# A change to a kernel

A Trainium2 kernel in Tile. Each change is traced through the code before it is run; then its result is given, and at the end why.

## The inputs

From the reference program:

~~~python
D_MODEL = 2048
BATCH = 1
SEQ = 256
DEPTH = 1
N_MEM = 256
HG_HEADS = 16
HG_KDIM = 128
HG_VDIM = 128
D_HG = HG_HEADS * HG_KDIM
D_HG_V = HG_HEADS * HG_VDIM
M2_HEADS = 32
M2_HEADDIM = 64
D_M2 = M2_HEADS * M2_HEADDIM
M2_GROUPS = 8
M2_DSTATE = 128
M2_CONV = 4
D_XBC = D_M2 + 2 * M2_GROUPS * M2_DSTATE
CHUNK = 64
XA_HEADS = 4
XA_HEADDIM = D_MODEL // XA_HEADS
D_FF = 5632
FFN_CONV = 3
NORM_EPS = 1e-6
M2_NORM_EPS = 1e-5
LB_FLOOR = 1e-30
IN_SPLITS = (D_HG, D_HG, D_HG_V, D_HG_V, D_M2, D_XBC, M2_HEADS, D_MODEL, D_MODEL)
N_IN = D_HG + D_HG + D_HG_V + D_HG_V + D_M2 + D_XBC + M2_HEADS + D_MODEL + D_MODEL
kernel_name = "hybrid_hgrn2_mamba2_gated_xattn_convglu"
_drawn_inputs = setup_inputs
def setup_inputs(seed: int = 0) -> dict:
    key = jax.random.key(seed)
    ks = jax.random.split(key, 32)
    L = DEPTH
    f32 = jnp.float32
    def nrm(k, shape, scale):
        return jax.random.normal(k, shape, f32) * scale
    dt0 = jnp.exp(jax.random.uniform(ks[8], (L, M2_HEADS), f32) * (math.log(0.1) - math.log(0.001))
                  + math.log(0.001))
    return {
        "x": nrm(ks[0], (BATCH, SEQ, D_MODEL), 1.0),
        "mem": nrm(ks[1], (BATCH, N_MEM, D_MODEL), 1.0),
        "mix_norm_g": 1.0 + nrm(ks[2], (L, D_MODEL), 0.02),
        "w_in": nrm(ks[3], (L, D_MODEL, N_IN), D_MODEL ** -0.5),
        "hg_lb_logits": 1.0 + nrm(ks[4], (L, D_HG), 0.3),
        "hg_norm_g": 1.0 + nrm(ks[5], (L, D_HG_V), 0.02),
        "m2_conv_w": nrm(ks[6], (L, M2_CONV, D_XBC), M2_CONV ** -0.5),
        "m2_conv_b": nrm(ks[7], (L, D_XBC), 0.02),
        "m2_dt_bias": dt0 + jnp.log(-jnp.expm1(-dt0)),
        "m2_A_log": jnp.log(jax.random.uniform(ks[9], (L, M2_HEADS), f32, 1.0, 16.0)),
        "m2_D": 1.0 + nrm(ks[10], (L, M2_HEADS), 0.1),
        "m2_norm_g": 1.0 + nrm(ks[11], (L, D_M2), 0.02),
        "w_branch_hg": nrm(ks[12], (L, D_HG_V, D_MODEL), D_HG_V ** -0.5),
        "w_branch_m2": nrm(ks[13], (L, D_M2, D_MODEL), D_M2 ** -0.5),
        "w_out": nrm(ks[14], (L, D_MODEL, D_MODEL), D_MODEL ** -0.5),
        "mem_norm_g": 1.0 + nrm(ks[15], (D_MODEL,), 0.02),
        "xa_norm_g": 1.0 + nrm(ks[16], (L, D_MODEL), 0.02),
        "xa_wq": nrm(ks[17], (L, D_MODEL, D_MODEL), D_MODEL ** -0.5),
        "xa_wkv": nrm(ks[18], (L, D_MODEL, 2 * D_MODEL), D_MODEL ** -0.5),
        "xa_wo": nrm(ks[19], (L, D_MODEL, D_MODEL), D_MODEL ** -0.5),
        "ffn_norm_g": 1.0 + nrm(ks[20], (L, D_MODEL), 0.02),
        "ffn_w_up": nrm(ks[21], (L, D_MODEL, 2 * D_FF), D_MODEL ** -0.5),
        "ffn_conv_w": nrm(ks[22], (L, FFN_CONV, D_FF), FFN_CONV ** -0.5),
        "ffn_conv_b": nrm(ks[23], (L, D_FF), 0.02),
        "ffn_w_down": nrm(ks[24], (L, D_FF, D_MODEL), D_FF ** -0.5),
        "final_norm_g": 1.0 + nrm(ks[25], (D_MODEL,), 0.02),
    }
def setup_inputs(seed=0):
    import zlib
    import numpy as np
    out = dict(_drawn_inputs(seed))
    spreads = {}
    factors = {'hg_norm_g': 5.746,
     'm2_conv_b': 4.096,
     'm2_norm_g': 6.069,
     'mem_norm_g': 8.0,
     'xa_norm_g': 8.0,
     'ffn_norm_g': 4.325,
     'ffn_conv_b': 6.233,
     'final_norm_g': 2.725}
    for name, (base, spread) in spreads.items():
        noise = np.random.default_rng([zlib.crc32(name.encode()), seed]).standard_normal(out[name].shape)
        drawn = base * np.exp(spread * noise) if base else spread * noise
        out[name] = __import__('jax').numpy.asarray(drawn.astype(out[name].dtype))
    for name, factor in factors.items():
        out[name] = (out[name] * factor).astype(out[name].dtype)
    return out
~~~

## The kernel

This version passes the check below. Parts that the changes do not touch are left out, as marked.

~~~python
from contextlib import ExitStack
import numpy as np
import concourse.bass as bass
import concourse.tile as tile
from concourse import mybir
from concourse._compat import with_exitstack
F32 = mybir.dt.float32
F32R = mybir.dt.float32r
I32 = mybir.dt.int32
U8 = mybir.dt.uint8
AF = mybir.ActivationFunctionType
ALU = mybir.AluOpType
AX = mybir.AxisListType
PSUM = bass.MemoryType.PSUM
DRAM = bass.MemoryType.DRAM
P = 128
T = 256
D = 2048
KD = D // P
FF = 5632
KF = FF // P
HEADS = 16
GROUPS = 8
EPS = 1e-6
M2_EPS = 1e-5
LN2 = 0.6931471805599453
LEVELS = (1, 2, 4, 8, 16, 32, 64)
PCOLS = {}
# ... lines 29 to 34 left out
NPAR = _off
SMALL = 5
B = 32
NS = 6
NST = 7
def down_steps(half):
    rest = list(range(NST, KF // 2))
    if half:
        rest = rest[-4:] + rest[:-4]
    steps = []
    for s, ordinary in enumerate((3, 2, 1, 2, 1, 1, 1) if half else (2, 2, 2, 2, 2, 2, 1)):
        steps += [(False, rest.pop(0)) for _ in range(ordinary)] + [(True, s)]
    return steps + [(False, k) for k in rest]
MASKW = SMALL * B
CONSTW = P + T + P + B
@with_exitstack
def hybrid_trunk(ctx, tc, xT, memT, par, cst, msk, w_k0, w_ka, w_va, w_hg, w_hv, w_hog, w_ghg, w_bhg, w_dt,
                 w_z, w_m2, w_gm2, w_bm2, w_out, w_q, w_o, w_up, w_dn, fin_g, outT):
    nc = tc.nc
    V, S, G, PE = nc.vector, nc.scalar, nc.gpsimd, nc.tensor
    cp = ctx.enter_context(tc.tile_pool(name="cp", bufs=1))
    dp = ctx.enter_context(tc.tile_pool(name="dp", bufs=1, space=DRAM))
    big = ctx.enter_context(tc.tile_pool(name="big", bufs=1))
    wp = ctx.enter_context(tc.tile_pool(name="wp", bufs=3))
    pj = ctx.enter_context(tc.tile_pool(name="pj", bufs=4, space=PSUM))
    pl = ctx.enter_context(tc.tile_pool(name="pl", bufs=2, space=PSUM))
    pm_ = ctx.enter_context(tc.tile_pool(name="pmisc", bufs=2, space=PSUM))
    pin = []
    def mm(*args, **kwargs):
        ins = PE.matmul(*args, **kwargs)
        if pin:
            tc.keep_in_program_order(ins)
    order = [w_ka[n] for n in range(KD - NS)]
    order += [w_hv[0, i] for i in range(4)] + [w_hog[0, i] for i in range(4)]
    for h in range(1, HEADS, 2):
        order += [w_hg[h - 1 + i // 2, i % 2] for i in range(4)]
        q = h // 4 + 1
        tok = w_ghg[h % 4 // 2] if q == HEADS // 4 else w_hog[q] if h % 4 == 1 else w_hv[q]
        order += [tok[i] for i in range(4)]
    order += [w_dt[0]] + [w_z[0, i] for i in range(4)] + [w_m2[0, i] for i in range(4)]
    for c in range(4):
        order += [w_ghg[c, i] for i in range(4) if c >= 2] + [w_bhg[c, i] for i in range(4)]
    for g in range(1, GROUPS):
        order += [w_z[g // 2, i] for i in range(4) if g % 2 == 0] + [w_m2[g, i] for i in range(4)]
    NF = 2
    order += [w_gm2[c, i] for c in range(NF) for i in range(4)]
    for c in range(4):
        order += [w_bm2[c, i] for i in range(4)]
        if c + NF < 4:
            order += [w_gm2[c + NF, i] for i in range(4)]
    order += [w_out[n] for n in range(KD)]
    order += [w_q[n] for n in range(KD)]
# ... lines 87 to 92 left out
    AHEAD = 2
    WB = 5
    ready = []
    state = {"issued": 0, "used": 0}
    def halves(w, c, d, table=None):
        raw, cols, parts = w
        half = (cols // 256) * 128
        a, b = (0, half) if c < half else (half, cols)
        if c == a:
            hi = wp.tile([P, 1024], F32R, name="hi", bufs=WB)
            lo = wp.tile([P, 1024], F32R, name="lo", bufs=WB)
            parts.append((a, b, hi, lo))
        _, _, hi, lo = parts[-1]
        if table:
            with tc.tile_critical():
                nc.scalar.preload_act_table_set(table)
                S.copy(out=hi[:, c - a:d - a], in_=raw[:, c:d])
        else:
            S.copy(out=hi[:, c - a:d - a], in_=raw[:, c:d])
        V.tensor_tensor(out=lo[:, c - a:d - a], in0=raw[:, c:d],
                        in1=hi[:, c - a:d - a].bitcast(F32), op=ALU.subtract)
    def fetch(pool=wp, name="raw", bufs=3):
        src = order[state["issued"]]
        state["issued"] += 1
        w = (pool.tile([P, 2048], F32, name=name, bufs=bufs), src.shape[1], [])
        return src, w
    def issue():
# ... lines 120 to 123 left out
        if seven:
            ready.append(seven_forms(w[0]))
            return
        half = (cols // 256) * 128
        last = state["issued"] == len(order) - KF // 2 + 2
        halves(w, 0, half, "natural_log_exp_and_others" if last else None)
        halves(w, half, cols)
        ready.append(w[2])
    def seven_forms(raw):
        b11, b22, b12, b21 = [raw[:, 512 * i:512 * (i + 1)] for i in range(4)]
        forms = []
        def both(c, d):
            hi = wp.tile([P, 1024], F32R, name="hi", bufs=WB)
            lo = wp.tile([P, 1024], F32R, name="lo", bufs=WB)
            S.copy(out=hi[:, 0:d - c], in_=raw[:, c:d])
            V.tensor_tensor(out=lo[:, 0:d - c], in0=raw[:, c:d], in1=hi[:, 0:d - c].bitcast(F32),
                            op=ALU.subtract)
            forms.extend((hi[:, i:i + 512], lo[:, i:i + 512]) for i in range(0, d - c, 512))
# ... lines 142 to 151 left out
    def step():
        pin.append(True)
        for gen in list(background):
            if next(gen, False) is False:
                background.remove(gen)
        pin.pop()
    def drain():
        while background:
            step()
    def pause(n):
        for _ in range(n):
            yield True
    def prefetch(ahead):
        while state["issued"] < min(state["used"] + ahead, len(order)):
            issue()
    def weights():
        step()
        prefetch(1 + AHEAD)
        state["used"] += 1
        parts = ready.pop(0)
        return parts if state["used"] - 1 in sums else viewer(parts)
    def viewer(parts):
        def view(j, width):
            for a, b, hi, lo in parts:
                if a <= j * width < b:
                    o = j * width - a
                    return hi[:, o:o + width], lo[:, o:o + width]
        return view
# ... lines 180 to 192 left out
    def mm_run(ps, w, items, first, last, low_first=False):
        hl_run(ps, [(*w(j, P), hl) for j, hl in items], first, last, low_first)
    def project(hl):
        w = weights()
        ps = pj.tile([P, 512], F32, name="proj")
        mm_run(ps, w, [(k, hl[:, k, :]) for k in range(KD)], True, True, state["used"] % 2 == 0)
        return ps
    def project_tok(hl):
        ps = [pj.tile([P, 512], F32, name="proj") for _ in range(2)]
        for i in range(4):
            w = weights()
            for j in range(4):
                k = 4 * i + j
                wh, wl = w(j, 512)
                for g in range(2):
                    x1 = hl[:, k, g * P:(g + 1) * P]
                    x2 = hl[:, k, T + g * P:T + (g + 1) * P]
                    mm(ps[g], lhsT=x1, rhs=wh, start=(k == 0), stop=False)
                    mm(ps[g], lhsT=x1, rhs=wl, start=False, stop=False)
                    mm(ps[g], lhsT=x2, rhs=wh, start=False, stop=(k == KD - 1))
        return ps
    def join(pool, ps, out):
        tmp = pool.tile([P, T], F32, name="jt", bufs=2)
        S.copy(out=tmp, in_=ps[:, T:2 * T])
        V.tensor_tensor(out=out, in0=ps[:, 0:T], in1=tmp, op=ALU.add)
    def join_add(pool, ps, res, out):
        tmp = pool.tile([P, T], F32, name="jt", bufs=2)
        V.tensor_tensor(out=out, in0=ps[:, 0:T], in1=res, op=ALU.add)
        S.copy(out=tmp, in_=ps[:, T:2 * T])
        V.tensor_tensor(out=out, in0=out, in1=tmp, op=ALU.add)
    def split_scaled(dst, src, g):
        S.activation(out=dst[:, 0:T], in_=src, func=AF.Copy, scale=g)
        V.scalar_tensor_tensor(out=dst[:, T:2 * T], in0=src, scalar=g, in1=dst[:, 0:T].bitcast(F32),
                               op0=ALU.mult, op1=ALU.subtract)
    def split(dst, src):
        S.copy(out=dst[..., 0:T], in_=src)
        V.tensor_tensor(out=dst[..., T:2 * T], in0=src, in1=dst[..., 0:T].bitcast(F32), op=ALU.subtract)
    def rsqrt(out, ps, scale, eps_t):
        S.activation(out=out, in_=ps, func=AF.Ln, bias=eps_t, scale=scale)
        S.activation(out=out, in_=out, func=AF.Exp, scale=-0.5)
    def sumsq(pool, acc, src, first):
        if first:
            S.activation(out=acc, in_=src, func=AF.Square)
        else:
            sq = pool.tile([P, T], F32, name="sq", bufs=2)
            S.activation(out=sq, in_=src, func=AF.Square)
            V.tensor_tensor(out=acc, in0=acc, in1=sq, op=ALU.add)
    def row_rsqrt(pool, out, acc):
        ps = pm_.tile([P, 512], F32, name="misc")
        mm(ps[:, 0:T], lhsT=ones, rhs=acc, start=True, stop=True)
        rsqrt(out, ps[:, 0:T], 1.0 / D, eps_t)
    def col_rsqrt(out, acc):
        ps = pm_.tile([P, 512], F32, name="misc")
        for g in range(2):
            mm(ps[:, g:g + 1], lhsT=acc[:, g * P:(g + 1) * P], rhs=ones[:, 0:1],
                      start=True, stop=True)
        rsqrt(out, ps[:, 0:2], 1.0 / D, eps_t)
    s1 = big.tile([P, KD, 512], F32R, name="s1")
    s2 = big.tile([P, KD, 512], F32R, name="s2")
    par_t = cp.tile([P, NPAR], F32, name="par_t")
    cst_t = cp.tile([P, CONSTW], F32, name="cst_t")
    msk_t = cp.tile([P, MASKW], U8, name="msk_t")
    ones = cp.tile([P, P], F32, name="ones")
    eps_t = cp.tile([P, 1], F32, name="eps_t")
    eps2_t = cp.tile([P, 1], F32, name="eps2_t")
# ... lines 258 to 260 left out
    def pc(name, i=0, n=1):
        o, _ = PCOLS[name]
        return par_t[:, o + i:o + i + n]
# ... lines 264 to 267 left out
    kT_d = dp.tile([P, KD, T], F32, name="kT_d")
    h2_d = dp.tile([KD, P, T], F32, name="h2_d")
    rows_d = dp.tile([T, D], F32, name="rows_d")
    cum_d = dp.tile([32, T], F32, name="cum_d")
    r_mc = cp.tile([P, 2], F32, name="r_mc")
    with tc.tile_pool(name="st", bufs=1) as st:
        mraw = st.tile([P, KD, T], F32, name="mraw")
        xraw = big.tile([P, KD, T], F32, name="h")
        mski = st.tile([P, MASKW], I32, name="mski")
        macc = st.tile([P, T], F32, name="macc")
        xacc = st.tile([P, T], F32, name="xacc")
        r_mb = st.tile([P, T], F32, name="r_mb")
        r_xb = st.tile([P, T], F32, name="r_xb")
        nc.scalar.dma_start(out=par_t[:, 0:7 * KD], in_=par[:, 0:7 * KD])
        nc.scalar.preload_act_table_set("natural_log_exp_and_others")
        wps = pm_.tile([P, 512], F32, name="misc")
        for _ in range(8):
            mm(wps[:, 0:P], lhsT=ones, rhs=ones, start=True, stop=True)
        pss = [pj.tile([P, 512], F32, name="proj") for _ in range(4)] \
            + [pl.tile([P, 512], F32, name="lev") for _ in range(NS - 4)]
        W = NS * P
        def first_block(k, raw):
            split_scaled(s1[:, k, :], mraw[:, k, :], pc("mem_g", k))
            hi = wp.tile([P, 1024], F32R, name="hi", bufs=WB)
            lo = wp.tile([P, 1024], F32R, name="lo", bufs=WB)
            for c, d in ((0, W // 2), (W // 2, W)) if k < 2 else ((0, W),):
                S.copy(out=hi[:, c:d], in_=raw[:, c:d])
                V.tensor_tensor(out=lo[:, c:d], in0=raw[:, c:d], in1=hi[:, c:d].bitcast(F32),
                                op=ALU.subtract)
            sumsq(st, macc, mraw[:, k, :], k == 0)
            return hi, lo
        def column(n, k):
            c = slice(n * P, (n + 1) * P)
            return parts[k][0][:, c], parts[k][1][:, c], s1[:, k, :]
        parts = {}
        for kk in range(KD // 2):
            raw = st.tile([P, 2 * W], F32, name="raw0", bufs=4)
            if kk == 0:
                for k in range(2):
                    nc.sync.dma_start(out=mraw[:, k, :], in_=memT[:, k, :])
                    nc.sync.dma_start(out=raw[:, k * W:(k + 1) * W],
                                      in_=w_k0[kk, :, k * W:(k + 1) * W])
            else:
                nc.sync.dma_start(out=mraw[:, 2 * kk:2 * kk + 2, :], in_=memT[:, 2 * kk:2 * kk + 2, :])
                nc.sync.dma_start(out=raw, in_=w_k0[kk])
# ... lines 313 to 324 left out
        for n in range(KD):
            ps = pss[n] if n < len(pss) else project(s1)
            if n == 0:
                row_rsqrt(st, r_mb, macc)
# ... lines 329 to 341 left out
            if n >= 10:
                for k in range((n - 10) * KD // 6, (n - 9) * KD // 6):
                    u = st.tile([P, T], F32, name="u", bufs=2)
# ... lines 345 to 347 left out
            kt = st.tile([P, T], F32, name="kt", bufs=2)
# ... lines 349 to 352 left out
        lb = st.tile([P, 4, KD], F32, name="lb")
        V.tensor_tensor(out=lb[:, 0], in0=pc("lb", 0, KD), in1=pc("lb", 0, KD), op=ALU.subtract)
        S.activation(out=lb[:, 0], in_=lb[:, 0], func=AF.Exp)
        V.reciprocal(out=lb[:, 1], in_=lb[:, 0])
        V.tensor_tensor(out=lb[:, 0], in0=lb[:, 0], in1=lb[:, 1], op=ALU.mult)
        V.tensor_tensor(out=lb[:, 1], in0=lb[:, 0], in1=lb[:, 0], op=ALU.subtract)
        qsc = cp.tile([P, KD], F32, name="qsc")
# ... lines 360 to 363 left out
        S.activation(out=lb[:, 3], in_=lb[:, 2], func=AF.Ln)
        lnl = cp.tile([P, KD], F32, name="lnl")
        nlnl = cp.tile([P, KD], F32, name="nlnl")
        V.tensor_scalar(out=lnl, in0=lb[:, 3], scalar1=-60.0 * LN2, scalar2=None, op0=ALU.add)
        V.tensor_scalar(out=nlnl, in0=lnl, scalar1=-1.0, scalar2=None, op0=ALU.mult)
    pm = big.tile([P, 2, D], F32, name="h")
    mx = ctx.enter_context(ExitStack())
    mp = mx.enter_context(tc.tile_pool(name="mp", bufs=1))
    ab = [mp.tile([P, 3 * P], F32, name=f"a{i}") for i in range(2)]
    for a in ab:
        G.memset(a, 0.0)
    def softplus_neg_abs(x, w, absolute=False):
        if not absolute:
            S.activation(out=w, in_=x, func=AF.Abs)
            x = w
        S.activation(out=w, in_=x, func=AF.Exp, scale=-1.0)
        S.activation(out=w, in_=w, func=AF.Ln, bias=1.0)
    def free(t, off, dims):
        return bass.AP(t.tensor, t.offset + off, [list(t.ap[0])] + [list(d) for d in dims])
    def hg_values():
        ps = project_tok(s2)
        v = mp.tile([P, 2, 512], F32, name="vc", bufs=2)
        for g in range(2):
            S.copy(out=v[:, g, :], in_=ps[g])
        return v
    def hg_gates():
        ps = project_tok(s2)
        w = mp.tile([P, 2, 512], F32, name="sz", bufs=2)
        sg = mp.tile([P, 2, 512], F32, name="sg", bufs=2)
        for g in range(2):
            S.activation(out=w[:, g, :], in_=ps[g], func=AF.Abs)
            S.activation(out=sg[:, g, :], in_=ps[g], func=AF.Relu, scale=-1.0)
        softplus_neg_abs(w, w, absolute=True)
        V.tensor_tensor(out=sg, in0=sg, in1=w, op=ALU.add)
        S.activation(out=sg, in_=sg, func=AF.Exp, scale=-1.0)
        return sg
    def hg_project(h):
        ps = project(s2)
        kq = mp.tile([P, 2, T], F32, name="kq", bufs=2)
        tmp = mp.tile([P, T], F32, name="jt", bufs=2)
        S.activation(out=tmp, in_=ps[:, T:2 * T], func=AF.Copy, scale=qsc[:, h:h + 1])
        V.scalar_tensor_tensor(out=kq[:, 1, :], in0=ps[:, 0:T], scalar=qsc[:, h:h + 1], in1=tmp,
                               op0=ALU.mult, op1=ALU.add)
        ps = project(s2)
        zz = mp.tile([P, 1, T], F32, name="sz", bufs=2)
        join(mp, ps, zz[:, 0, :])
        return kq, zz
    def turned(y, n, name):
        yq = mp.tile([P, 64 * n], F32, name="yq", bufs=1)
        V.transpose(out=yq, in_=y)
        yd = dp.tile([n * B, T], F32, name=name, bufs=4)
        for b in range(P // B):
            G.dma_start(out=yd.rearrange("(n i) (b f) -> b i n f", i=B, b=P // B)[b],
                        in_=yq[b * B:(b + 1) * B, :].rearrange("i (n f) -> i n f", n=n))
        return yd
    def split_turned(dst, yc, g):
        y = mp.tile([P, T], F32, name="jt", bufs=2)
        S.activation(out=y.rearrange("p (g b t) -> p g b t", b=P // B, g=2),
                     in_=yc.rearrange("p (b g t) -> p g b t", b=P // B, g=2), func=AF.Copy, scale=g)
        split(dst, y)
    def hg_scan(h, kq, zz, v, sg):
        hv = slice((h % 4) * P, (h % 4 + 1) * P)
        yield from pause(2 * (h % 2))
        w = mp.tile([P, 2, T], F32, name="w", bufs=1)
        S.activation(out=w[:, 0, :], in_=zz[:, 0, :], func=AF.Abs)
        S.activation(out=w[:, 1, :], in_=zz[:, 0, :], func=AF.Abs, bias=nlnl[:, h:h + 1])
        softplus_neg_abs(w, w, absolute=True)
        lf = mp.tile([P, T], F32, name="lf", bufs=1)
# ... lines 432 to 435 left out
        bb = mp.tile([P, 2, T], F32, name="bb", bufs=1)
        V.tensor_tensor_scan(out=bb[:, 1, :], data0=smask, data1=lf, initial=0.0,
                             op0=ALU.mult, op1=ALU.add)
        S.mul(out=bb[:, 0, :], in_=bb[:, 1, :], mul=-1.0)
        t = mp.tile([P, T], F32, name="t", bufs=1)
        V.scalar_tensor_tensor(out=t, in0=zz[:, 0, :], scalar=0.0, in1=w[:, 0, :],
                               op0=ALU.max, op1=ALU.add)
        S.activation(out=kq[:, 0, :], in_=t, func=AF.Exp, scale=-1.0)
        ql = mp.tile([P, T // B, B + B // 2], F32, name="ql", bufs=1)
        q1 = ql[:, :, B:B + B // 2]
        S.copy(out=ql[:, :, 0:B], in_=kq[:, 1, :].rearrange("p (b t) -> p b t", t=B))
        S.activation(out=q1, in_=free(lf, 1, [(B, T // B), (2, B // 2)]), func=AF.Exp)
        e = [mp.tile([P, 3, T], F32, name=f"e{j}", bufs=1) for j in range(2)]
        lev = {hw: e[i // 3][:, i % 3, :] for i, hw in enumerate(LEVELS[1:])}
        for j in range(2):
            for hw in LEVELS[1 + 3 * j:4 + 3 * j]:
                nb = T // (2 * hw)
                V.tensor_tensor(out=lev[hw].rearrange("p (n c i) -> p n c i", c=2, i=hw),
                                in0=free(bb, 0, [(2 * hw, nb), (T + hw, 2), (1, hw)]),
                                in1=free(bb, hw - 1, [(2 * hw, nb), (T, 2), (0, hw)]),
                                op=ALU.subtract)
            S.activation(out=e[j], in_=e[j], func=AF.Exp)
        ec = mp.tile([P, T], F32, name="ec", bufs=1)
        S.activation(out=ec[:, 0:P], in_=bb[:, 0, 0:P], func=AF.Exp, bias=bb[:, 1, P - 1:P])
        S.activation(out=ec[:, P:T], in_=bb[:, 1, P:T], func=AF.Exp)
        yield True
        V.tensor_tensor(out=q1, in0=q1, in1=free(kq, T + 1, [(B, T // B), (2, B // 2)]), op=ALU.mult)
        for hw in LEVELS[1:]:
# ... lines 464 to 468 left out
        V.tensor_tensor(out=ecv, in0=ecv, in1=free(kq, 0, [(T + P, 2), (1, P)]), op=ALU.mult)
        yield from pause(2)
        a = ab[h % 2]
        lp = pl.tile([P, 512], F32, name="lev")
        ep = pl.tile([P, 512], F32, name="lev")
# ... lines 474 to 498 left out
        S.copy(out=a[:, P:2 * P], in_=ep[:, 0:P])
        sm = mp.tile([P, 2, B], F32, name="sm", bufs=1)
# ... lines 501 to 512 left out
        for g in range(2):
            V.tensor_copy(out=a[0:2 * B, 2 * g * P + 2 * B:2 * g * P + 4 * B],
                          in_=lp[g * 2 * B:(g + 1) * 2 * B, o64:o64 + 2 * B])
        for blk in range(P // B):
            rows = slice(blk * B, (blk + 1) * B)
            V.tensor_copy(out=free(a[rows, :], blk * B, [(2 * P, 2), (1, B)]), in_=sm[rows])
        gap = 4 if h + 1 < HEADS else 2
        yield from pause(gap)
        ps = pm_.tile([P, 512], F32, name="misc")
        mm(ps[:, 0:P], lhsT=a[:, 0:P], rhs=v[:, 0, hv], start=True, stop=True)
        mm(ps[:, P:T], lhsT=a[:, P:T], rhs=v[:, 0, hv], start=True, stop=False)
        mm(ps[:, P:T], lhsT=a[:, T:3 * P], rhs=v[:, 1, hv], start=False, stop=True)
        y = mp.tile([P, T], F32, name="y", bufs=1)
        yv = y.rearrange("p (b g c) -> p g b c", g=2, c=B)
        pv = ps[:, 0:T].rearrange("p (g b c) -> p g b c", g=2, c=B)
        V.tensor_tensor(out=yv, in0=pv, in1=sg[:, :, hv].rearrange("p g (b c) -> p g b c", c=B),
                        op=ALU.mult)
        r = mp.tile([P, 4], F32, name="rt", bufs=2)
        for g in range(2):
            S.activation(out=pv[:, g], in_=yv[:, g], func=AF.Square, accum_out=r[:, g:g + 1])
        rsqrt(r[:, 2:4], r[:, 0:2], 1.0 / P, eps_t)
        for g in range(2):
            S.activation(out=yv[:, g], in_=yv[:, g], func=AF.Copy, scale=r[:, 2 + g:3 + g])
        yd = turned(y, P // B, "y_d")
        yc = mp.tile([P, T], F32, name="yc", bufs=2)
        G.dma_start(out=yc, in_=yd)
        yield from pause(gap)
        split_turned(yh[:, h, :], yc, pc("hg_g", h))
    yh = big.tile([P, KD, 512], F32R, name="s1")
    vs, sgs = [hg_values()], [hg_gates()]
    for h in range(HEADS):
        background.append(hg_scan(h, *hg_project(h), vs[h // 4], sgs[h // 4]))
        if h % 2 and h // 4 + 1 == HEADS // 4:
            c = h % 4 // 2
            for g, ps in enumerate(project_tok(s2)):
                S.copy(out=pm[:, g, c * 512:(c + 1) * 512], in_=ps)
        elif h % 4 == 1:
            sgs.append(hg_gates())
        elif h % 4 == 3:
            vs.append(hg_values())
    dt_tok = cp.tile([P, 2, 32, 2], F32, name="dt_tok")
    cum_tok = cp.tile([P, 2, 32], F32, name="cum_tok")
    def m2_dt():
        ps = project(s2)
        rows = mp.tile([P, 2, T], F32, name="bb", bufs=1)
        raw, cum = rows[:, 0, :], rows[:, 1, :]
# ... lines 559 to 561 left out
        w = mp.tile([P, T], F32, name="lf", bufs=1)
        softplus_neg_abs(raw[0:32], w[0:32])
        V.scalar_tensor_tensor(out=raw[0:32], in0=raw[0:32], scalar=0.0, in1=w[0:32],
                               op0=ALU.max, op1=ALU.add)
        an = mp.tile([P, 1], F32, name="an", bufs=1)
        S.activation(out=an[0:32], in_=pc("alog")[0:32], func=AF.Exp)
        V.tensor_scalar(out=w[0:32], in0=raw[0:32], scalar1=an[0:32], scalar2=-1.0,
                        op0=ALU.mult, op1=ALU.mult)
        one = mp.tile([P, T], F32, name="r", bufs=1)
        V.memset(one[0:32], 1.0)
        V.tensor_tensor_scan(out=cum[0:32], data0=one[0:32], data1=w[0:32], initial=0.0,
                             op0=ALU.mult, op1=ALU.add)
        nc.sync.dma_start(out=cum_d, in_=cum[0:32])
        background.append(m2_dt_rows(raw, cum))
    def m2_dt_rows(raw, cum):
        yield from pause(2)
        ps = pm_.tile([P, 512], F32, name="misc")
        for g in range(2):
            for o, x in ((0, raw), (64, cum)):
                ins = PE.transpose(ps[:, o + 32 * g:o + 32 * g + 32], x[0:32, g * P:(g + 1) * P],
                                   eye[0:32, 0:32])
                tc.keep_in_program_order(ins)
        V.tensor_copy(out=dt_tok, in_=free(ps, 0, [(32, 2), (1, 32), (0, 2)]))
        V.tensor_copy(out=cum_tok, in_=ps[:, 64:128].rearrange("p (g h) -> p g h", g=2))
    def m2_chunk(g, i):
        return 2 * g + i if i < 2 else (16 + g if i == 2 else 24 + g)
    def m2_gates():
        zt = mp.tile([P, 2, 512], F32, name="sg", bufs=2)
        for q, ps in enumerate(project_tok(s2)):
            S.copy(out=zt[:, q, :], in_=ps)
        return zt
    def m2_project(g):
        sz = mp.tile([P, 4, T], F32, name="sz", bufs=2)
        cb = mp.tile([P, 4, T], F32, name="vc", bufs=2)
        nc.sync.dma_start(out=cb, in_=cum_d[4 * g:4 * g + 4, :].partition_broadcast(P))
        for i in range(4):
            c = m2_chunk(g, i)
            ps = project(s2)
            raw = mp.tile([P, T], F32, name="t", bufs=1)
            join(mp, ps, raw)
            o = sz[:, i, :]
            S.activation(out=o, in_=raw, func=AF.Identity, bias=pc("m2_cb", c),
                         scale=pc("m2_cw", 4 * c + 3))
            for s in range(1, 4):
                V.scalar_tensor_tensor(out=o[:, s:T], in0=raw[:, 0:T - s],
                                       scalar=pc("m2_cw", 4 * c + 3 - s), in1=o[:, s:T],
                                       op0=ALU.mult, op1=ALU.add)
        return sz, cb
    def m2_scan(g, sz, cb, zt):
        yield from pause(0 if g in (0, GROUPS - 1) else 1 + 2 * (g % 2))
        xc = mp.tile([P, 2 * T], F32, name="w", bufs=1)
        xv = xc.rearrange("p (m i t) -> p i m t", i=2, t=B)
        S.activation(out=xv, in_=sz[:, 0:2, :].rearrange("p i (m t) -> p i m t", t=B), func=AF.Silu)
        S.activation(out=sz[:, 2:4, :], in_=sz[:, 2:4, :], func=AF.Silu)
        if g % 2 == 0:
            S.activation(out=zt, in_=zt, func=AF.Silu)
        yd = turned(xc, T // B, "x_d")
        x = mp.tile([P, 2, T], F32, name="kq", bufs=2)
        G.dma_start(out=x, in_=yd.rearrange("(q p) c -> p q c", p=P))
        lm = [mp.tile([P, 2, 3 * P], F32, name=f"e{j}", bufs=1) for j in range(2)]
        for j in range(4):
            hd = 4 * g + j
            l = lm[j // 2][:, j % 2, :]
            S.activation(out=l[:, 0:T], in_=cb[:, j, :], func=AF.Relu, scale=-1.0,
                         bias=cum_tok[:, 0, hd:hd + 1])
            S.activation(out=l[:, T:3 * P], in_=cb[:, j, P:T], func=AF.Relu, scale=-1.0,
                         bias=cum_tok[:, 1, hd:hd + 1])
        for j in range(2):
            S.activation(out=lm[j], in_=lm[j], func=AF.Exp, scale=-1.0)
        yield from pause(2)
        bm, cm = sz[:, 2, :], sz[:, 3, :]
        ps = pm_.tile([P, 512], F32, name="misc")
        mm(ps[:, 0:T], lhsT=bm[:, 0:P], rhs=cm, start=True, stop=True)
        mm(ps[:, T:3 * P], lhsT=bm[:, P:T], rhs=cm[:, P:T], start=True, stop=True)
        cbm = ab[g % 2]
        own = [(2 * P, 2), (1, P)]
        V.tensor_tensor(out=free(cbm, 0, own), in0=free(ps, 0, own),
                        in1=free(tri, 0, [(0, 2), (1, P)]), op=ALU.mult)
        S.copy(out=cbm[:, P:T], in_=ps[:, P:T])
        for j in range(2):
            V.tensor_tensor(out=lm[j], in0=lm[j], in1=free(cbm, 0, [(0, 2), (1, 3 * P)]),
                            op=ALU.mult)
        xd = mp.tile([P, 2, T], F32, name="bb", bufs=1)
        for q in range(2):
            V.tensor_tensor(out=xd[:, q, :].rearrange("p (i b c) -> p i b c", i=2, c=B),
                            in0=x[:, q, :].rearrange("p (b i c) -> p i b c", i=2, c=B),
                            in1=free(dt_tok, 64 * q + 8 * g, [(4, 2), (1, 4), (0, B)]), op=ALU.mult)
        yield True
        yp = pm_.tile([P, 512], F32, name="misc")
        for j in range(4):
            rows = slice(64 * (j % 2), 64 * (j % 2) + 64)
            o = (j // 2) * T
            mm(yp[rows, o:o + T], lhsT=xd[:, 0, 64 * j:64 * j + 64], rhs=lm[j // 2][:, j % 2, 0:T],
                      start=True, stop=False)
            mm(yp[rows, o + P:o + T], lhsT=xd[:, 1, 64 * j:64 * j + 64],
                      rhs=lm[j // 2][:, j % 2, T:3 * P], start=False, stop=True)
        y = mp.tile([P, 2 * T], F32, name="kq", bufs=2)
        yv = y.rearrange("p (m i t) -> p i m t", i=2, t=B)
        for i in range(2):
            V.scalar_tensor_tensor(out=yv[:, i], in0=xv[:, i], scalar=pc("m2_d", 2 * g + i),
                                   in1=yp[:, i * T:(i + 1) * T].rearrange("p (m t) -> p m t", t=B),
                                   op0=ALU.mult, op1=ALU.add)
        yd = turned(y, T // B, "x_d")
        yt = mp.tile([P, 2, T], F32, name="bb", bufs=1)
        G.dma_start(out=yt, in_=yd.rearrange("(q p) c -> p q c", p=P))
        yield from pause(2)
        y = mp.tile([P, 2 * T], F32, name="kq", bufs=2)
        r = mp.tile([P, 4], F32, name="rt", bufs=2)
        z0 = g % 2 * T
        yv = y.rearrange("p (n q c) -> p q n c", q=2, c=B)
        for q in range(2):
            V.tensor_tensor(
# ... lines 674 to 678 left out
        rsqrt(r[:, 2:4], r[:, 0:2], 1.0 / T, eps2_t)
        for q in range(2):
            S.activation(out=yv[:, q], in_=yv[:, q], func=AF.Copy, scale=r[:, 2 + q:3 + q])
        yd = turned(y, T // B, "x_d")
        yc = mp.tile([P, 2, T], F32, name="yc", bufs=2)
        G.dma_start(out=yc, in_=yd.rearrange("(i p) t -> p i t", p=P))
        yield from pause(2)
        for i in range(2):
            split_turned(ym[:, 2 * g + i, :], yc[:, i, :], pc("m2_g", 2 * g + i))
    def gate():
        ps = project_tok(s2)
        sg = mp.tile([P, 2, 512], F32, name="sz", bufs=2)
        for g in range(2):
            S.activation(out=sg[:, g, :], in_=ps[g], func=AF.Sigmoid)
        return sg
    m2_dt()
    zt = m2_gates()
    scan = m2_scan(0, *m2_project(0), zt)
    for c in range(4):
        o = pm[:, :, c * 512:(c + 1) * 512]
        if c < 2:
            sg = o
            S.activation(out=o, in_=o, func=AF.Sigmoid)
        else:
            sg = gate()
        if c == 3:
            background.append(scan)
        ps = project_tok(yh)
        for g in range(2):
            V.tensor_tensor(out=o[:, g, :], in0=ps[g], in1=sg[:, g, :], op=ALU.mult)
    ym = big.tile([P, KD, 512], F32R, name="s1")
    for g in range(1, GROUPS):
        if g % 2 == 0:
            zt = m2_gates()
        background.append(m2_scan(g, *m2_project(g), zt))
    def turn(c):
        for j in range(2):
            tp = pl.tile([P, 512], F32, name="lev")
            for i in range(2):
                for g in range(2):
                    n = 4 * c + 2 * j + i
                    ins = PE.transpose(tp[:, i * T + g * P:i * T + (g + 1) * P],
                                       pm[:, g, n * P:(n + 1) * P], eye)
                    tc.keep_in_program_order(ins)
            split(mg[:, 4 * c + 2 * j:4 * c + 2 * j + 2, :], tp.rearrange("p (n t) -> p n t", n=2))
    def turn_later(c, steps):
        yield from pause(steps)
        turn(c)
    sgs = [gate() for c in range(NF)]
    for c in range(4):
        if c == 2:
            mg = big.tile([P, KD, 512], F32R, name="s2")
            background.append(turn_later(0, 2))
        elif c == 3:
            background += [turn_later(1, 1), turn_later(2, 2)]
        ps = project_tok(ym)
        sg = sgs[c]
        for g in range(2):
            V.tensor_tensor(out=sg[:, g, :], in0=ps[g], in1=sg[:, g, :], op=ALU.mult)
            o = pm[:, g, c * 512:(c + 1) * 512]
            V.tensor_tensor(out=o, in0=o, in1=sg[:, g, :], op=ALU.add)
        if c + NF < 4:
            sgs.append(gate())
    drain()
    background.append(turn_later(3, 1))
    mx.close()
    xp = ctx.enter_context(ExitStack())
    ap = xp.enter_context(tc.tile_pool(name="ap", bufs=1))
    h1 = big.tile([P, KD, T], F32, name="h")
    u2 = big.tile([P, KD, 512], F32R, name="s1")
    acc = ap.tile([P, T], F32, name="acc", bufs=1)
    pss = [pj.tile([P, 512], F32, name="proj") for _ in range(4)]
# ... lines 751 to 756 left out
    for n in range(KD):
        if n % 2 == 0:
            xr = ap.tile([P, 2, T], F32, name="xr", bufs=2)
            nc.sync.dma_start(out=xr, in_=xT[:, n:n + 2, :])
        ps = pss[n] if n < 4 else project(mg)
        join_add(ap, ps, xr[:, n % 2, :], h1[:, n, :])
        split_scaled(u2[:, n, :], h1[:, n, :], pc("xa_g", n))
        sumsq(ap, acc, h1[:, n, :], n == 0)
    r_qc = ap.tile([P, 2], F32, name="r_qc")
    col_rsqrt(r_qc, acc)
    qs_c = ap.tile([P, 2], F32, name="qs_c")
    V.tensor_scalar(out=qs_c, in0=r_qc, scalar1=512.0 ** -0.5, scalar2=None, op0=ALU.mult)
    m2s = big.tile([P, KD, 512], F32R, name="s2")
    pTs = []
    def attend(h, qT, kT):
        yield True
        prs = []
        for g in range(2):
            ps = pm_.tile([P, 512], F32, name="misc")
            hl_run(ps, [(qT[:, c, g * P:(g + 1) * P], qT[:, c, T + g * P:T + (g + 1) * P],
                         kT[:, c, :]) for c in range(4)], True, True)
            pr = ap.tile([P, T], F32, name="pr", bufs=2)
            join(ap, ps, pr)
            mxv = ap.tile([P, 4], F32, name="mxv", bufs=2)
            V.tensor_reduce(out=mxv[:, 0:1], in_=pr, axis=AX.X, op=ALU.max)
            V.tensor_scalar(out=mxv[:, 1:2], in0=mxv[:, 0:1], scalar1=qs_c[:, g:g + 1],
                            scalar2=-1.0, op0=ALU.mult, op1=ALU.mult)
            S.activation(out=pr, in_=pr, func=AF.Exp, bias=mxv[:, 1:2],
                         scale=qs_c[:, g:g + 1], accum_out=mxv[:, 2:3])
            V.reciprocal(out=mxv[:, 3:4], in_=mxv[:, 2:3])
            V.tensor_scalar(out=pr, in0=pr, scalar1=mxv[:, 3:4], scalar2=None, op0=ALU.mult)
            prs.append(pr)
        yield True
        pT = ap.tile([P, 2, 512], F32R, name="pT", bufs=4)
        for g in range(2):
            tp = pl.tile([P, 512], F32, name="lev")
# ... lines 793 to 797 left out
            V.tensor_tensor(out=pT[:, :, T + g * P:T + (g + 1) * P], in0=tv, in1=hi.bitcast(F32),
                            op=ALU.subtract)
        pTs.append(pT)
    def weigh(h, v):
        for c in range(4):
            cs = slice(c * P, (c + 1) * P)
            ps = pm_.tile([P, 512], F32, name="misc")
            hl_run(ps, [(v[:, 2 * m, cs], v[:, 2 * m + 1, cs], pTs[h][:, m, :]) for m in range(2)],
                   True, True)
            o = ap.tile([P, T], F32, name="o", bufs=2)
            join(ap, ps, o)
            split(oh[:, 4 * h + c, :], o)
            if c == 1:
                yield True
    for h in range(4):
        kr = ap.tile([P, 4, T], F32, name="kr", bufs=1)
        nc.sync.dma_start(out=kr, in_=kT_d[:, 4 * h:4 * h + 4, :])
        kT = ap.tile([P, 4, 512], F32R, name="kH", bufs=2)
        S.copy(out=kT[:, :, 0:T], in_=kr)
        V.tensor_tensor(out=kT[:, :, T:2 * T], in0=kr, in1=kT[:, :, 0:T].bitcast(F32),
                        op=ALU.subtract)
        qT = ap.tile([P, 4, 512], F32R, name="qT", bufs=1)
        for c in range(4):
            k = 4 * h + c
            if c % 2 == 0:
                mr = ap.tile([P, 2, T], F32, name="xr", bufs=2)
                nc.sync.dma_start(out=mr, in_=memT[:, k:k + 2, :])
            ps = project(u2)
            q = ap.tile([P, T], F32, name="o", bufs=2)
            join(ap, ps, q)
            split(qT[:, c, :], q)
            split_scaled(m2s[:, k, :], mr[:, c % 2, :], pc("mem_g", k))
        background.append(attend(h, qT, kT))
    oh = big.tile([P, KD, 512], F32R, name="s1")
    for h in range(4):
        ps = project_tok(m2s)
        v = ap.tile([P, 4, 512], F32R, name="kH", bufs=2)
        for m in range(2):
            r = r_mc[:, m:m + 1]
            S.activation(out=v[:, 2 * m, :], in_=ps[m], func=AF.Copy, scale=r)
            V.scalar_tensor_tensor(out=v[:, 2 * m + 1, :], in0=ps[m], scalar=r,
                                   in1=v[:, 2 * m, :].bitcast(F32), op0=ALU.mult, op1=ALU.subtract)
        background.append(weigh(h, v))
    drain()
    u3 = big.tile([P, KD, 512], F32R, name="s2")
    acc = ap.tile([P, T], F32, name="acc", bufs=1)
    for n in range(KD):
        ps = project(oh)
        join_add(ap, ps, h1[:, n, :], h1[:, n, :])
        ht = ap.tile([P, T], F32, name="o", bufs=2)
# ... lines 848 to 851 left out
    r_f = cp.tile([P, T], F32, name="r_f")
    row_rsqrt(ap, r_f, acc)
    xp.close()
    fp = ctx.enter_context(tc.tile_pool(name="fp", bufs=1))
    ha = fp.tile([P, KF - 24, 512], F32R, name="ha")
    hb = big.tile([P, 8, 512], F32R, name="h")
    hc = big.tile([P, KD, 512], F32R, name="s1")
# ... lines 859 to 861 left out
    fu = fx.enter_context(tc.tile_pool(name="fu", bufs=1))
    h2_sq = h2_d.rearrange("n (b i) t -> i (n b) t", i=B)
    for c in range(KF):
# ... lines 865 to 870 left out
        g = fu.tile([P, T], F32, name="g", bufs=1)
        join(fu, ps, g)
        V.tensor_tensor(out=g, in0=g, in1=r_f, op=ALU.mult)
        gc = fu.tile([P, T], F32, name="gc", bufs=2)
        S.activation(out=gc, in_=g, func=AF.Identity, bias=pc("f_cb", c), scale=pc("f_cw", 3 * c + 2))
        for s in range(1, 3):
            V.scalar_tensor_tensor(out=gc[:, s:T], in0=g[:, 0:T - s],
                                   scalar=pc("f_cw", 3 * c + 2 - s), in1=gc[:, s:T],
                                   op0=ALU.mult, op1=ALU.add)
        S.activation(out=gc, in_=gc, func=AF.Gelu)
        V.tensor_tensor(out=gc, in0=gc, in1=r_f, op=ALU.mult)
        ps = project(u3)
        up = fu.tile([P, T], F32, name="up", bufs=1)
# ... lines 884 to 887 left out
    fd = ctx.enter_context(tc.tile_pool(name="fd", bufs=1))
    xs = big.tile([P, NST, 3, 256], F32R, name="s2")
    def inputs(k, g):
        return hid[k][:, g * P:(g + 1) * P], hid[k][:, T + g * P:T + (g + 1) * P]
    def input_forms(s):
        k = 2 * s
        tmp = fd.tile([P, 4, 512], F32, name="c")
# ... lines 895 to 901 left out
        S.copy(out=xs[:, s, :, 0:P], in_=three)
        V.tensor_tensor(out=xs[:, s, :, P:2 * P], in0=three, in1=xs[:, s, :, 0:P].bitcast(F32),
                        op=ALU.subtract)
        S.copy(out=ha[:, k, P:T], in_=y3)
        V.tensor_tensor(out=ha[:, k, T + P:2 * T], in0=y3, in1=ha[:, k, P:T].bitcast(F32),
                        op=ALU.subtract)
    def mm_tok(ps, x, w, start=False, stop=False):
        mm(ps, lhsT=x[0], rhs=w[0], start=start, stop=False)
        mm(ps, lhsT=x[0], rhs=w[1], start=False, stop=False)
        mm(ps, lhsT=x[1], rhs=w[0], start=False, stop=stop)
    rows = outT.rearrange("(g p) c -> p g c", p=P)
    ss = fd.tile([P, 2, 5], F32, name="ss")
    for i in range(2):
        steps = down_steps(i)
        acc = [pj.tile([P, 512], F32, name="proj") for _ in range(4)]
        own = [pl.tile([P, 512], F32, name="lev") for _ in range(2)] \
            + [pm_.tile([P, 512], F32, name="misc") for _ in range(2)]
        if i:
            acc, own = own, acc
        for j, (seven, q) in enumerate(steps):
# ... lines 922 to 924 left out
            if j == 10 * i:
                gr = fd.tile([P, 1024], F32, name="gr")
# ... lines 927 to 942 left out
            elif seven:
                y1, x2, x4 = [(xs[:, q, n, 0:P], xs[:, q, n, P:2 * P]) for n in range(3)]
                a11, y3 = inputs(2 * q, 0), inputs(2 * q, 1)
                a12, a22 = inputs(2 * q + 1, 0), inputs(2 * q + 1, 1)
                one = dict(start=q == 0, stop=q == NST - 1)
                mm_tok(own[0], a11, w[0], **one)
                mm_tok(acc[1], x4, w[1])
                mm_tok(own[3], y3, w[2], **one)
                mm_tok(acc[0], a12, w[3])
                mm_tok(own[2], x2, w[4], **one)
                mm_tok(own[1], y1, w[5], **one)
                mm_tok(acc[2], a22, w[6])
            else:
                for k in range(2):
                    for b in range(4):
                        mm_tok(acc[b], inputs(2 * q + k, b // 2), w(2 * k + b % 2, 512),
                               start=j == 0 and k == 0, stop=j == len(steps) - 1 and k == 1)
            if seven and q == NST - 1:
                c = fd.tile([P, 4, 512], F32, name="c") if i == 0 else \
                    big.tile([P, 4, 512], F32, name="h")
# ... lines 963 to 967 left out
                for b in range(4):
                    hr = fd.tile([P, 512], F32, name="hr", bufs=2)
                    o = 1024 * i + b % 2 * 512
                    nc.sync.dma_start(out=hr, in_=rows_d[b // 2 * P:(b // 2 + 1) * P, o:o + 512])
                    V.tensor_tensor(out=c[:, b, :], in0=c[:, b, :], in1=hr,
                                    op=ALU.subtract if b == 2 else ALU.add)
        if i == 0:
            for b in range(4):
                g, n = b // 2, b % 2
                V.tensor_tensor(out=c[:, b, :], in0=acc[b], in1=c[:, b, :],
                                op=ALU.subtract if b == 2 else ALU.add)
                S.activation(out=acc[b], in_=c[:, b, :], func=AF.Square,
                             accum_out=ss[:, g, n:n + 1])
            first = c
    def then(ins):
        tc.keep_in_program_order(ins)
    two = wp.tile([P, 4, 512], F32, name="raw", bufs=3)
    for b, c0, c1, slot in ((0, 0, 512, 2), (1, 0, 512, 3), (2, 0, 512, 2), (3, 0, 256, 3),
# ... lines 986 to 988 left out
        then(V.tensor_tensor(out=o, in0=acc[b][:, c0:c1], in1=o,
                             op=ALU.subtract if b == 2 else ALU.add))
        then(S.activation(out=acc[b][:, c0:c1], in_=o, func=AF.Square,
                          accum_out=ss[:, g, slot:slot + 1]))
        then(V.tensor_tensor(out=two[:, b, c0:c1], in0=o, in1=gr[:, n * 512 + c0:n * 512 + c1],
                             op=ALU.mult))
        if n == 1 and (g == 0 or slot == 4):
            r = fd.tile([P, 2], F32, name="r", bufs=2)
            then(V.tensor_reduce(out=r[:, 0:1], in_=ss[:, g, 0:4 + g], axis=AX.X, op=ALU.add))
            then(S.activation(out=r[:, 1:2], in_=r[:, 0:1], func=AF.Ln, bias=eps_t, scale=1.0 / D))
            then(S.activation(out=r[:, 1:2], in_=r[:, 1:2], func=AF.Exp, scale=-0.5))
            s = r[:, 1:2]
            one = first[:, 2 * g:2 * g + 2, :]
            x, y = two[:, 2 * g, :], two[:, 2 * g + 1, :]
            if g == 0:
                then(S.activation(out=one, in_=one, func=AF.Copy, scale=s))
                then(V.tensor_scalar(out=two[:, 0:2, :], in0=two[:, 0:2, :], scalar1=s, scalar2=None,
                                     op0=ALU.mult))
            else:
                then(V.tensor_scalar(out=one, in0=one, scalar1=s, scalar2=None, op0=ALU.mult))
                then(S.activation(out=x, in_=x, func=AF.Copy, scale=s))
                then(V.tensor_scalar(out=y, in0=y, scalar1=s, scalar2=None, op0=ALU.mult))
# ... lines 1011 to 1013 left out
def _cols(w):
    k, n = w.shape
    return np.ascontiguousarray(
        w.reshape(k // P, P, n // P, P).transpose(2, 1, 0, 3)).reshape(n // P, P, k)
def _toks(w):
    k, n = w.shape
    return np.ascontiguousarray(
        w.reshape(4, k // (4 * P), P, n // 512, 512).transpose(3, 0, 2, 1, 4)
    ).reshape(n // 512, 4, P, 2048)
def _vec(v):
    return np.asarray(v).reshape(-1, P).T
def _tokens(x):
    return np.ascontiguousarray(np.asarray(x).reshape(T, KD, P).transpose(2, 1, 0))
def _layout(inp):
# ... lines 1028 to 1048 left out
    def put(name, a):
        o, w = PCOLS[name]
        par[:a.shape[0], o:o + w] = a
# ... lines 1052 to 1072 left out
    cst[:, P + T + P:] = np.tile(np.eye(B, dtype=f), (P // B, 1))
# ... lines 1074 to 1088 left out
def kernel(**inputs):
# ... lines 1090 to 1094 left out
    for name, a in arrays.items():
        feed[f"in_{name}"] = np.ascontiguousarray(a)
        args.append(nc.dram_tensor(f"in_{name}", a.shape, mybir.dt.from_np(a.dtype),
                                   kind="ExternalInput").ap())
    out = nc.dram_tensor("out", (T, D), F32, kind="ExternalOutput").ap()
# ... lines 1100 to 1104 left out
~~~

## The check

Each version is built for the chip and then run in the instruction-level simulator with its race detector on. The run must end, and the outputs must be finite and agree with the reference within bounds. A version can fail by a data race, a semaphore race, a deadlock, NaN or inf, wrong values, a read of memory that it has not written, or a refusal by the build. The simulator fills memory that was never written with NaN and refuses most reads of bytes that still belong to an earlier tile. Tile gives a tile its slot at its first write; tiles of one tag take their slots in the order in which the code first writes them, while other ready work may be reordered; a deadlock over slots is found when the kernel is built.

## Change 1, to the kernel above

~~~diff
--- before.py
+++ after.py
@@ -76,7 +76,7 @@
         order += [w_ghg[c, i] for i in range(4) if c >= 2] + [w_bhg[c, i] for i in range(4)]
     for g in range(1, GROUPS):
         order += [w_z[g // 2, i] for i in range(4) if g % 2 == 0] + [w_m2[g, i] for i in range(4)]
-    NF = 2
+    NF = 3
     order += [w_gm2[c, i] for c in range(NF) for i in range(4)]
     for c in range(4):
         order += [w_bm2[c, i] for i in range(4)]
@@ -409,7 +409,7 @@
         join(mp, ps, zz[:, 0, :])
         return kq, zz
     def turned(y, n, name):
-        yq = mp.tile([P, 64 * n], F32, name="yq", bufs=1)
+        yq = mp.tile([P, 64 * n], F32, name="yq", bufs=2)
         V.transpose(out=yq, in_=y)
         yd = dp.tile([n * B, T], F32, name=name, bufs=4)
         for b in range(P // B):
@@ -516,8 +516,7 @@
         for blk in range(P // B):
             rows = slice(blk * B, (blk + 1) * B)
             V.tensor_copy(out=free(a[rows, :], blk * B, [(2 * P, 2), (1, B)]), in_=sm[rows])
-        gap = 4 if h + 1 < HEADS else 2
-        yield from pause(gap)
+        yield from pause(4)
         ps = pm_.tile([P, 512], F32, name="misc")
         mm(ps[:, 0:P], lhsT=a[:, 0:P], rhs=v[:, 0, hv], start=True, stop=True)
         mm(ps[:, P:T], lhsT=a[:, P:T], rhs=v[:, 0, hv], start=True, stop=False)
@@ -536,7 +535,7 @@
         yd = turned(y, P // B, "y_d")
         yc = mp.tile([P, T], F32, name="yc", bufs=2)
         G.dma_start(out=yc, in_=yd)
-        yield from pause(gap)
+        yield from pause(4)
         split_turned(yh[:, h, :], yc, pc("hg_g", h))
     yh = big.tile([P, KD, 512], F32R, name="s1")
     vs, sgs = [hg_values()], [hg_gates()]
@@ -567,7 +566,7 @@
         S.activation(out=an[0:32], in_=pc("alog")[0:32], func=AF.Exp)
         V.tensor_scalar(out=w[0:32], in0=raw[0:32], scalar1=an[0:32], scalar2=-1.0,
                         op0=ALU.mult, op1=ALU.mult)
-        one = mp.tile([P, T], F32, name="r", bufs=1)
+        one = mp.tile([P, T], F32, name="jt", bufs=2)
         V.memset(one[0:32], 1.0)
         V.tensor_tensor_scan(out=cum[0:32], data0=one[0:32], data1=w[0:32], initial=0.0,
                              op0=ALU.mult, op1=ALU.add)
@@ -626,9 +625,11 @@
                          bias=cum_tok[:, 0, hd:hd + 1])
             S.activation(out=l[:, T:3 * P], in_=cb[:, j, P:T], func=AF.Relu, scale=-1.0,
                          bias=cum_tok[:, 1, hd:hd + 1])
-        for j in range(2):
-            S.activation(out=lm[j], in_=lm[j], func=AF.Exp, scale=-1.0)
-        yield from pause(2)
+        with tc.tile_critical():
+            nc.scalar.preload_act_table_set("natural_log_exp_and_others")
+            S.activation(out=lm[0], in_=lm[0], func=AF.Exp, scale=-1.0)
+        S.activation(out=lm[1], in_=lm[1], func=AF.Exp, scale=-1.0)
+        yield from pause(3)
         bm, cm = sz[:, 2, :], sz[:, 3, :]
         ps = pm_.tile([P, 512], F32, name="misc")
         mm(ps[:, 0:T], lhsT=bm[:, 0:P], rhs=cm, start=True, stop=True)
@@ -664,7 +665,7 @@
         yd = turned(y, T // B, "x_d")
         yt = mp.tile([P, 2, T], F32, name="bb", bufs=1)
         G.dma_start(out=yt, in_=yd.rearrange("(q p) c -> p q c", p=P))
-        yield from pause(2)
+        yield from pause(3)
         y = mp.tile([P, 2 * T], F32, name="kq", bufs=2)
         r = mp.tile([P, 4], F32, name="rt", bufs=2)
         z0 = g % 2 * T
@@ -682,12 +683,12 @@
         yd = turned(y, T // B, "x_d")
         yc = mp.tile([P, 2, T], F32, name="yc", bufs=2)
         G.dma_start(out=yc, in_=yd.rearrange("(i p) t -> p i t", p=P))
-        yield from pause(2)
+        yield from pause(4 if g + 1 < GROUPS else 3)
         for i in range(2):
             split_turned(ym[:, 2 * g + i, :], yc[:, i, :], pc("m2_g", 2 * g + i))
-    def gate():
+    def gate(name="sz"):
         ps = project_tok(s2)
-        sg = mp.tile([P, 2, 512], F32, name="sz", bufs=2)
+        sg = mp.tile([P, 2, 512], F32, name=name, bufs=2)
         for g in range(2):
             S.activation(out=sg[:, g, :], in_=ps[g], func=AF.Sigmoid)
         return sg
@@ -698,7 +699,7 @@
         o = pm[:, :, c * 512:(c + 1) * 512]
         if c < 2:
             sg = o
-            S.activation(out=o, in_=o, func=AF.Sigmoid)
+            tc.keep_in_program_order(S.activation(out=o, in_=o, func=AF.Sigmoid))
         else:
             sg = gate()
         if c == 3:
@@ -724,7 +725,7 @@
     def turn_later(c, steps):
         yield from pause(steps)
         turn(c)
-    sgs = [gate() for c in range(NF)]
+    sgs = [gate("sg" if c == 2 else "sz") for c in range(NF)]
     for c in range(4):
         if c == 2:
             mg = big.tile([P, KD, 512], F32R, name="s2")
@@ -738,7 +739,7 @@
             o = pm[:, g, c * 512:(c + 1) * 512]
             V.tensor_tensor(out=o, in0=o, in1=sg[:, g, :], op=ALU.add)
         if c + NF < 4:
-            sgs.append(gate())
+            sgs.append(gate("sg"))
     drain()
     background.append(turn_later(3, 1))
     mx.close()
~~~

### Trace

1. Hunks in order.
- `NF` 2 to 3: the `order` of the `w_gm2` blocks, and how many `gate()` calls precede the first `project_tok(ym)`.
- `yq` bufs 1 to 2: pool `mp`, SBUF.
- `hg_scan`: `pause(gap)` becomes `pause(4)` twice; this alters head 15 only.
- `m2_dt`: `one` moves from tag "r" to tag "jt" (bufs 2), same shape.
- `m2_scan`: the first Exp goes into a critical section with a table preload; `pause(2)` becomes `pause(3)` before the B C product, `pause(3)` before the norm, and `pause(4)` or `pause(3)` before the final split.
- `gate(name)`: tag "sz" or "sg".
- `keep_in_program_order` on the two Sigmoids over `pm`.
- The `gate` calls for c=2 and c=3 use "sg".

2. Does the weight order still match its use? With NF=3 the list is gm2[0..2], bm2[0], gm2[3], bm2[1..3]. The code calls three gates, then `project_tok(ym)` for c=0, then `gate("sg")` because `0 + 3 < 4`, then c=1..3. The sequences agree, and the total stays at 32 blocks.

3. `yq`: one more slot. At most n=8, so 64*8*4 = 2048 bytes per partition. Tag "r" of `mp` (1 KiB) disappears from `m2_dt`. Growth is about 1 KiB; the total cannot be formed from the printed parts.

4. Head 15: does `yh[:, 15, :]` get written before `project_tok(yh)` reads it? Its printed yields are 2+1+2+4+4 = 13, so its last part runs at its 14th step, barring yields in the omitted lines. After the append come 4 steps (`project_tok(s2)`), 1 (`m2_dt`), 4 (`m2_gates`) and 4 (`m2_project(0)`), which is 13. The 14th is the first `weights()` of `project_tok(yh)`; k=15 is read only after the 17th. The printed yields leave the write ahead of the read. Its `sg` read now falls after `zt` is written, but "sg" has two slots, and `zt` takes that of `sgs[2]`, whose last reader was head 11.

5. `one` in "jt": `V.memset(one[0:32], 1.0)` writes rows 0..31 before the scan reads rows 0..31. These are fp32 SBUF operands on VectorE. Closed by that line.

6. Critical section: it writes `lm[0]` only, and `lm[1]` follows on the same engine. Every element was written by the Relu pairs (0:256 and 256:384). The Exp keeps its operands.

7. Now the `m2_scan` pauses. Count steps t from the append of `scan` for g=0. Name the parts A (write `xc`, `x`, `lm`), B (`cbm`, `xd`), C (`yp`, `y`, `yt`), D (norm) and E (split). With append time t0 and initial pause a: A at t0+1+a, B at +3, C at +4, D at +7, E at +11 after A (+10 for g=7).
- g=0: t0=0, a=0: A1 B4 C5 D8 E12. `ym` is bound after t=4, before E12.
- g=1: t0=8, a=3: A12 B15 C16 D19 E23.
- g=2: t0=16, a=1: A18 B21 C22 D25 E29.
- g=3: t0=20, a=3: A24 B27 C28 D31 E35.
- g=4: t0=28: A30 B33 C34 D37 E41.
- g=5: t0=32: A36 B39 C40 D43 E47.
- g=6: t0=40, a=1: A42 B45 C46 D49 E53.
- g=7: t0=44, and `pause(0 if g in (0, GROUPS - 1) ...` gives a=0: A45 B48 C49 D52 E55.

8. Is `ym` complete before `project_tok(ym)`? The three gates take t=45..56 and the first read follows t=57. E53 and E55 come earlier, so that closes.

9. Do the single-slot tags stay disjoint? Tag "w" (`xc`, bufs=1) is written at A and last read at C through `in0=xv[:, i]`. For g=1..6 the intervals are 12-16, 18-22, 24-28, 30-34, 36-40 and 42-46, all disjoint. For g=7 the interval begins at 45, before g=6 ends at 46. In step 45 the list runs g=6 part B, then g=7 part A; g=6 part C waits for step 46. With the old pauses, g=6 had C at 45 and ran before g=7's A in that same step, so this crossing is new.

10. Could reordering resolve it, by letting g=6's C run before g=7's A? Follow "kq". The code first writes, in order: x6 (A42), x7 (A45, `G.dma_start(out=x, ...)`), y6 (C46, `scalar_tensor_tensor(out=yv[:, i], in0=xv[:, i], ...)`). Tiles of one tag get their first writes in that order, so y6's first write must come after x7's.
- x7's DMA reads `yd`, which comes from `turned(xc, ...)` on xc7.
- xc7's first write, the Silu, needs the only "w" slot, held by xc6.
- xc6 is released only after its last readers, the C46 instructions that write y6.
- y6 must wait for x7.
This closes a cycle: x7, xc7, release of xc6, y6, x7. A free second "kq" slot does not help, since the order is what blocks.

11. Do other tags cross too? `lm` ("e0", "e1", bufs=1): lm7 is written at A45, while C46's matmuls still read lm6 as `rhs`. "bb" (bufs=1): yt6 is written at C46 and is the input staged for D49, while xd7 is written at B48. The consumer of `yt` is partly left out, but the "w"/"kq" cycle does not need it.

12. The "sg" gates: c=2's tile is written after t=56, and zt for g=6 has its last use at D52. c=3's comes after t=64. Both slots are free by then. `sz` for g=7 is read at B48, before the gates that reuse its slot matter. These close.

13. `keep_in_program_order` on the Sigmoids: `o` is in `pm`, whose columns 0:1024 were copied in by the loop over heads. The inputs precede them.

14. Weighing: the weight order, `yh`, `ym` and the "sg" tags hold on the printed lines. The cycle in step 10 comes from fixed step counts and the order of first writes, so no schedule escapes it. It should be met while slots are assigned at build time, before any value is computed. The forecast is a deadlock over slots between groups 6 and 7.

Verdict before the run: it deadlocks (chance of passing: 5 in 100).

### Result

The version deadlocked.

~~~text
DeadlockException: Deadlock detected!
Tile w_9882 (needed by I-9883, InstActivation from kernel.py::613) is waiting for a slot of tag 'w' (without tag= or offset=, a tile's tag is its name) of pool 'mp' (bufs=1); all of that tag's slots are held by w_9670.
Tile sz_10284 (needed by I-10285, InstActivation from kernel.py::693) is waiting for a slot of tag 'sz' (without tag= or offset=, a tile's tag is its name) of pool 'mp' (bufs=2); all of that tag's slots are held by sz_10084, sz_9608.
Tile proj_10586 (needed by I-10598, InstMatmult from kernel.py::64) is waiting for a slot of tag 'proj' (without tag= or offset=, a tile's tag is its name) of pool 'pj' (bufs=4); all of that tag's slots are held by proj_10087, proj_10088, proj_10444, proj_10445.
Tile hi_10554 (needed by I-10556, InstTensorCopy from kernel.py::111) is waiting for a slot of tag 'hi' (without tag= or offset=, a tile's tag is its name) of pool 'wp' (bufs=5); all of that tag's slots are held by hi_10482, hi_10486, hi_10516, hi_10520, hi_10550.
Tile raw_10656 (needed by I-10657, InstDMACopy from kernel.py::123) is waiting for a slot of tag 'raw' (without tag= or offset=, a tile's tag is its name) of pool 'wp' (bufs=3); all of that tag's slots are held by raw_10548, raw_10588, raw_10622.
If the tiles on a line above must be live at the same time, raise bufs= for their tag or give some of them another tag.
  line 1101, in kernel: with tile.TileContext(nc) as tc:
~~~

## Trying a fix

Steps 9 and 10 found it: `w_9882`, wanted by the Silu at line 613, is `xc` of group 7, and `w_9670` is `xc` of group 6. The `sz`, `proj`, `hi` and `raw` waits follow. Group 7's first part can start one step later.

~~~diff
--- before.py
+++ after.py
@@ -608,5 +608,5 @@
         return sz, cb
     def m2_scan(g, sz, cb, zt):
-        yield from pause(0 if g in (0, GROUPS - 1) else 1 + 2 * (g % 2))
+        yield from pause(0 if g == 0 else 1 if g + 1 == GROUPS else 1 + 2 * (g % 2))
         xc = mp.tile([P, 2 * T], F32, name="w", bufs=1)
         xv = xc.rearrange("p (m i t) -> p i m t", i=2, t=B)
~~~

Group 7 moves to A46 B49 C50 D53 E56. In step 46 group 6's C runs first in the list, and in step 49 its D precedes group 7's B, so "w", "e0", "e1", "bb" and "kq" no longer cross. E56 still precedes the first `ym` read after step 57. B49 frees "sz" before the second gate's write after step 52. No tile is added; left-out lines and the race detector remain the risk. Chance of passing: 88 in 100.

The patched version passed the check.

The run confirms that starting group 7 one step later clears the deadlock and that no second fault lay behind it for the check; the patched version was not run on a chip. The patch cures the fault for the check with "w" still at one slot and every line of the change kept. It gives up one step of lead: the final split moves from step 55 to 56. The new initial pause affects group 7 only.

## Why change 1 failed

The check states the rule: tiles of one tag are first written in code order. With one slot, a later tile's first write also waits for the release of the earlier tile. The build deadlocks when that release needs a write that must itself follow the later tile's first write, by data or by the order of its own tag. Before the change group 6's last read of `xc` and group 7's first write shared step 45, and `step()` advances `background` in append order, so group 6 came first.

On a chip. The build stops while the instructions are being ordered, so no program exists and nothing reaches a chip.

The trace in hindsight. The trace's forecast was right. Step 9 decided it, and step 10 turned the crossing into a cycle. Step 10's "kq" list leaves out group 5's `y` at 43, which does not alter the order of `x` and `y`. The message confirms the crossing on "w"; the link through "kq" is not printed there. Step 4 rested on left-out lines of `hg_scan`, and no run tested it alone. Step 11's crossings on "e0", "e1" and "bb" are absent from the patched version: group 6's matmuls run at 46 and its norm at 49, each ahead of group 7 in that step. The norm's use of `yt` is in left-out lines.

To carry over. When pauses in interleaved generators change, recompute the step of each tile's last read and of the first write that takes over its slot. Where the two cross, look whether the work that does the last read must itself wait for that write; if it need not, reordering can still resolve the crossing. Include groups with a special initial pause and, within one step, the list order.
